# A change to a kernel

A Trainium2 kernel in raw Bass. Each change is traced through the code before it is run; then its result is given, and at the end why.

## The inputs

From the reference program:

~~~python
D_MODEL = 1024
BATCH = 1
SEQ = 1024
DEPTH = 2
CHUNK = 64
Q_BLOCK = 128
SB_HEADS = 4
SB_HEAD_DIM = 64
SB_WIDTH = SB_HEADS * SB_HEAD_DIM
SSM_HEADS = 8
SSM_HEAD_DIM = 64
SSM_WIDTH = SSM_HEADS * SSM_HEAD_DIM
SSM_GROUPS = 2
SSM_STATE = 64
SSM_CONV = 4
SSM_CONV_DIM = SSM_WIDTH + 2 * SSM_GROUPS * SSM_STATE
SC_WIDTH = 256
SC_CONV = 3
MIX_WIDTH = SB_WIDTH + SSM_WIDTH + SC_WIDTH
IN_SEGMENTS = (SB_WIDTH, SB_WIDTH, SB_WIDTH,
               SSM_WIDTH, SSM_CONV_DIM, SSM_HEADS,
               SC_WIDTH, SC_WIDTH, SC_WIDTH)
IN_WIDTH = sum(IN_SEGMENTS)
PEER_HEADS = 4
PEER_KEY_DIM = 256
PEER_NKEYS = 128
PEER_TOPK = 16
PEER_EXPERTS = PEER_NKEYS * PEER_NKEYS
TOKEN_BLOCK = 128
EPS = 1e-6
kernel_name = 'hybrid_stickbreak_ssd_shortconv_peer'
_drawn_inputs = setup_inputs
def setup_inputs(seed: int = 0) -> dict:
    key = jax.random.key(seed)
    ks = jax.random.split(key, 20)
    f32 = jnp.float32
    def nrm(k, shape, scale):
        return jax.random.normal(k, shape, f32) * scale
    dt = jnp.exp(jax.random.uniform(ks[6], (DEPTH, SSM_HEADS), f32, math.log(1e-3), math.log(1e-1)))
    return {
        'x': nrm(ks[0], (BATCH, SEQ, D_MODEL), 1.0),
        'norm1_w': 1.0 + nrm(ks[1], (DEPTH, D_MODEL), 0.05),
        'w_in': nrm(ks[2], (DEPTH, D_MODEL, IN_WIDTH), D_MODEL ** -0.5),
        'ssm_conv_w': nrm(ks[3], (DEPTH, SSM_CONV, SSM_CONV_DIM), SSM_CONV ** -0.5),
        'ssm_conv_b': nrm(ks[4], (DEPTH, SSM_CONV_DIM), 0.02),
        'ssm_dt_bias': dt + jnp.log(-jnp.expm1(-dt)),
        'ssm_A_log': jnp.log(jax.random.uniform(ks[7], (DEPTH, SSM_HEADS), f32, 1.0, 16.0)),
        'ssm_D': 1.0 + nrm(ks[8], (DEPTH, SSM_HEADS), 0.1),
        'ssm_norm_w': 1.0 + nrm(ks[9], (DEPTH, SSM_WIDTH), 0.05),
        'sc_conv_w': nrm(ks[10], (DEPTH, SC_CONV, SC_WIDTH), SC_CONV ** -0.5),
        'w_out': nrm(ks[11], (DEPTH, MIX_WIDTH, D_MODEL), MIX_WIDTH ** -0.5),
        'norm2_w': 1.0 + nrm(ks[12], (DEPTH, D_MODEL), 0.05),
        'peer_w_q': nrm(ks[13], (DEPTH, D_MODEL, PEER_HEADS * PEER_KEY_DIM), D_MODEL ** -0.5),
        'peer_sub_keys': nrm(ks[14], (DEPTH, 2, PEER_NKEYS, PEER_KEY_DIM // 2), (PEER_KEY_DIM // 2) ** -0.5),
        'peer_u': nrm(ks[15], (DEPTH, PEER_EXPERTS, D_MODEL), D_MODEL ** -0.5),
        'peer_v': nrm(ks[16], (DEPTH, PEER_EXPERTS, D_MODEL), 0.5),
        'final_norm_w': 1.0 + nrm(ks[17], (D_MODEL,), 0.05),
    }
def setup_inputs(seed=0):
    import zlib
    import numpy as np
    out = dict(_drawn_inputs(seed))
    spreads = {}
    factors = {}
    for name, (base, spread) in spreads.items():
        noise = np.random.default_rng([zlib.crc32(name.encode()), seed]).standard_normal(out[name].shape)
        drawn = base * np.exp(spread * noise) if base else spread * noise
        out[name] = jnp.asarray(drawn.astype(out[name].dtype))
    for name, factor in factors.items():
        out[name] = (out[name] * factor).astype(out[name].dtype)
    return out
~~~

## The kernel

This version passes the check below. Parts that the changes do not touch are left out, as marked.

~~~python
from contextlib import ExitStack
import concourse.bass as bass
from concourse import mybir
F32 = mybir.dt.float32
U32 = mybir.dt.uint32
ALU = mybir.AluOpType
ACT = mybir.ActivationFunctionType
AX = mybir.AxisListType.X
P = 128
D = 1024
KT = D // P
SEQ, DEPTH = 1024, 2
NB = SEQ // P
ITEMS = NB * DEPTH
IN_W = 2824
Q0, K0, V0, Z0, XBC0, DT0, SB0, SC0, SV0 = 0, 256, 512, 768, 1280, 2048, 2056, 2312, 2568
HD = 64
NH_SB, NH_SSM = 4, 8
NEXP = 16384
TOPK, PH = 16, 4
SLOTS = TOPK * PH
EPS = 1e-6
BIG = 1e30
WS = 2
CHUNKS = 2 * KT
RU, RV, RD = 2, 4, 4
GRP = 8
# ... lines 28 to 37 stand in the diff
        def ps(name, shape):
            return ctx.enter_context(nc.psum_tensor(name, shape, F32))
        def sem(name):
            return ctx.enter_context(nc.semaphore(name))
        win = sb("win", [P, KT, IN_W])
# ... lines 43 to 48 stand in the diff
        ident = sb("ident", [P, P])
        tri = sb("tri", [P, P])
        cmr = sb("cmr", [P, SEQ])
        cst = sb("cst", [P, ITEMS, 3])
        iota16 = sb("iota16", [P, TOPK])
        eps = sb("eps", [P, 1])
        kT = sb("kT", [P, 2, SEQ])
        vc = sb("vc", [P, NB, 256])
        state = sb("state", [P, 4, HD])
        pre = sb("pre", [P, 6, 3 + P])
        prod = sb("prod", [P, 2, 2 + P])
        xin = sb("xin", [P, D])
        hT = sb("hT", [P, KT, P])
# ... lines 62 to 67 stand in the diff
        dec = sb("dec", [P, 8])
        negA = sb("negA", [P, 8])
        AR = [sb(f"ar{i}", [P, D]) for i in range(6)]
        cbm = AR[5][:, 0:256].rearrange("p (g l) -> p g l", g=2)
        btok = AR[5][:, 256:384]
        scb = AR[5][:, 384:640].rearrange("p (c t) -> p c t", c=2)
        zs = AR[4][:, 512:1024]
# ... lines 75 to 91 left out
        wgt = sb("wgt", [P, SLOTS])
        uring = sb("uring", [P, RU, D])
        vring = sb("vring", [P, RV, D])
        diag = sb("diag", [P, RD, P])
# ... lines 96 to 103 stand in the diff
        s_const = sem("s_const")
        s_cst = sem("s_cst")
        s_stream = sem("s_stream")
        s_copy = sem("s_copy")
        s_out = sem("s_out")
        s_par = sem("s_par")
        s_win = [sem(f"s_win{k}") for k in range(KT)]
        s_wst = [sem(f"s_wst{k}") for k in range(WS)]
        s_wused = sem("s_wused")
        s_x = sem("s_x")
# ... lines 114 to 119 stand in the diff
        s_hist, s_qk, s_xbc, s_v, s_ez, s_evd = (sem("s_hist"), sem("s_qk"), sem("s_xbc"), sem("s_v"),
                                                 sem("s_ez"), sem("s_evd"))
        s_cpre, s_cexp, s_cT = sem("s_cpre"), sem("s_cexp"), sem("s_cT")
        s_dtr, s_sp, s_a = sem("s_dtr"), sem("s_sp"), sem("s_a")
        s_xtok, s_acs, s_eacs, s_seg, s_L, s_tok = (sem("s_xtok"), sem("s_acs"), sem("s_eacs"), sem("s_seg"),
                                                    sem("s_L"), sem("s_tok"))
        s_G, s_ydg, s_st, s_ys, s_yn, s_ynT = (sem("s_G"), sem("s_ydg"), sem("s_st"), sem("s_ys"),
                                               sem("s_yn"), sem("s_ynT"))
        s_z, s_zm, s_lg, s_cum, s_w, s_wTp, s_wT, s_pv, s_yT = (
            sem("s_z"), sem("s_zm"), sem("s_lg"), sem("s_cum"), sem("s_w"), sem("s_wTp"), sem("s_wT"),
            sem("s_pv"), sem("s_yT"))
        s_ysb = sem("s_ysb")
        s_mix, s_x2, s_xn2, s_h2, s_h2Tp, s_h2T, s_q2T, s_sc = (
            sem("s_mix"), sem("s_x2"), sem("s_xn2"), sem("s_h2"), sem("s_h2Tp"), sem("s_h2T"),
            sem("s_q2T"), sem("s_sc"))
        s_gd, s_ge, s_route = sem("s_gd"), sem("s_ge"), sem("s_route")
        s_lu = [sem(f"s_lu{k}") for k in range(RU)]
        s_lv = [sem(f"s_lv{k}") for k in range(RV)]
        s_free = sem("s_free")
        s_dot, s_gel, s_wgt, s_diag, s_vused = sem("s_dot"), sem("s_gel"), sem("s_wgt"), sem("s_diag"), sem("s_vused")
        s_vdve = sem("s_vdve")
        s_xo, s_fr, s_fin = sem("s_xo"), sem("s_fr"), sem("s_fin")
        def chain(eng, s, base):
            count = [0]
            def then(ins):
                count[0] += 1
                ins.then_inc(s, 1)
                eng.wait_ge(s, base + count[0])
            return then, count
        def wide(ap, n):
# ... lines 150 to 178 stand in the diff
                if c < KT:
                    src = w_out[bass.ds((m // NB) * D + c * P, P), :]
                else:
                    src = w_q[bass.ds((m // NB) * D + (c - KT) * P, P), :]
                sp.dma_start(wst[:, c % WS, :], src).then_inc(s_wst[c % WS], 16)
        def peer_stores(sp, n):
            sp.wait_ge(s_xo, n + 1)
            sp.sem_inc(s_fence, 1)
            sp.dma_start(stream[bass.ds((n + NB) * P, P), :], xo).then_inc(s_stream, 16)
# ... lines 188 to 243 stand in the diff
                act.wait_ge(s_zm, NH_SB * m + h + 1)
# ... lines 245 to 318 stand in the diff
            for i in range(4):
                pe.transpose(pC[:, i * P:(i + 1) * P], xbcT[:, i, :], ident[:, :])
            pe.transpose(pD[:, 0:P], xbcT[:, 4, :], ident[:, :])
            for g in range(2):
                lo = g * HD
# ... lines 324 to 337 stand in the diff
                               AR[3][:, h * HD:(h + 1) * HD], start=True, stop=True)
            mm.then_inc(s_ydg, 1)
            def scores(h):
                c, lo = h // 2, HD * (h % 2)
                for j in range(2):
# ... lines 343 to 384 stand in the diff
            mm.then_inc(s_h2Tp, 1)
# ... lines 386 to 439 stand in the diff
            s1 = AR[4][:, 256:512].rearrange("p (c t) -> p c t", c=2)
            sw = pk[:, SCW:SCW + 6].rearrange("p (j c) -> p j c", j=3)
            then(tt(s0, prod[:, :, 0:P], wide(sw[:, 0, :], P), ALU.mult))
# ... lines 443 to 467 stand in the diff
            dve.tensor_copy(btok[:, :], pD[:, 0:P])
            for g in range(2):
# ... lines 470 to 476 stand in the diff
            for g in range(2):
# ... lines 478 to 484 stand in the diff
            dve.wait_ge(s_eacs, m + 1)
            for g in range(2):
                lo = g * HD
                tt(state[lo:lo + HD, :, :], state[lo:lo + HD, :, :],
                   cd[lo:lo + HD, 4 * g:4 * g + 4, None].to_broadcast((HD, 4, HD)), ALU.mult)
            for g in range(2):
                ins = tt(h8(y)[:, 4 * g:4 * g + 4, :], (pB, pA)[g][:, 512:768].rearrange("p (h d) -> p h d", h=4),
                         wide(dts[:, 5, 4 * g:4 * g + 4], HD), ALU.mult)
            then(ins)
            for g in range(2):
                lo = g * HD
                ins = tt(state[lo:lo + HD, :, :], state[lo:lo + HD, :, :],
                         pC[lo:lo + HD, 256 * g:256 * g + 256].rearrange("p (h d) -> p h d", h=4), ALU.add)
# ... lines 498 to 504 stand in the diff
            def masked(h):
                dve.wait_ge(s_z, NH_SB * m + h + 1)
                if h >= 2:
# ... lines 508 to 538 stand in the diff
            then(dve.tensor_copy(tf[:, :, :], ti[:, :, :]))
            ht = t8[:, :, :].rearrange("p (h t) k -> p h t k", t=2)
            cand = AR[4][:, :].rearrange("p (h i j) -> p h i j", h=PH, i=TOPK)
            sq = (P, PH, TOPK, TOPK)
            for h in range(PH):
                ins = tt(cand[:, h, :, :], t8[:, 2 * h, :, None].to_broadcast((P, TOPK, TOPK)),
                         t8[:, 2 * h + 1, None, :].to_broadcast((P, TOPK, TOPK)), ALU.add)
# ... lines 546 to 555 stand in the diff
            then(ts(bab[:, 1, :], bpf, 15, None, ALU.bitwise_and))
# ... lines 557 to 563 stand in the diff
                    part = hot[:, h * TOPK:(h + 1) * TOPK, :]
                    ins = tt(part, part, tf[:, 2 * h + t, None, :].to_broadcast((P, TOPK, TOPK)), ALU.mult)
                then(ins)
# ... lines 567 to 573 left out
            tt(gateF[:, :, :], gateF[:, :, :], wide(gsum[:, 1, :], TOPK), ALU.mult).then_inc(s_route, 1)
            assert count[0] == DVE_STEPS, count
        def top16(row, dve, then, src, work, vals, idxs):
            def fenced(ins):
                then(ins)
                dve.sem_inc(s_fence, 1)
            for s, v in zip(src, vals):
                ins = dve.max(v[:, 0:8], s)
            fenced(ins)
            yield row + 1
            for s, w, v, i in zip(src, work, vals, idxs):
                dve.max_index(i[:, 0:8], v[:, 0:8], s)
                ins = dve.match_replace(w, v[:, 0:8], s, -3.0e38)
            fenced(ins)
            yield row + 2
            for w, v in zip(work, vals):
                ins = dve.max(v[:, 8:16], w)
            fenced(ins)
            yield row + 3
            for w, v, i in zip(work, vals, idxs):
                ins = dve.max_index(i[:, 8:16], v[:, 8:16], w)
# ... lines 595 to 623 left out
        def hand_over(dve, n, first):
            dve.wait_ge(s_route, n + 1)
            dve.tensor_copy(idxP[:, :], idxF[:, :])
            dve.tensor_copy(gateP[:, :], gateF[:, :, :].rearrange("p h k -> p (h k)"))
            dve.tensor_copy(xP[:, :], xin[:, :])
            dve.tensor_copy(hP[:, :], AR[1][:, :]).then_inc(s_hand, 1)
            dve.wait_ge(s_hand, n + 1)
# ... lines 631 to 652 left out
        def back_act(act, n, k, first):
            g = k // GRP
            if k % GRP == 0:
                s = slice(GRP * g, GRP * (g + 1))
                act.wait_ge(s_dot, SLOTS * n + GRP * (g + 1))
                act.activation(gel[:, s], dots[:, s], ACT.Gelu).then_inc(s_gel, 1)
            if k % RV != VD:
                r = pe_rows(k)
                act.wait_ge(s_wgt, NG * n + g + 1)
                if not (first and r < RD):
                    act.wait_ge(s_vused, NVP * n + r - RD + 1)
                act.activation(diag[:, r % RD, :], ident[:, :], ACT.Copy, scale=wgt[:, k:k + 1]).then_inc(s_diag, 1)
        def back_pe(pe, n, k):
            if k % RV != VD:
                r = pe_rows(k)
                pe.wait_ge(s_diag, NVP * n + r + 1)
                v_landed(pe, n, k)
                for j in range(2):
                    mm = pe.matmul(acc[:, j * 512:(j + 1) * 512], diag[:, r % RD, :],
                                   vring[:, k % RV, j * 512:(j + 1) * 512], start=(r == 0), stop=(r == NVP - 1))
                mm.then_inc(s_vused, 1)
        xo, fin = vring[:, 0, :], vring[:, 1, :]
        def finish_dve(dve, n):
            dve.wait_ge(s_vused, NVP * (n + 1))
            dve.wait_ge(s_vdve, NVD * (n + 1))
            dve.tensor_tensor(xo, xP[:, :], acc[:, :], ALU.add).then_inc(s_xo, 1)
            dve.wait_ge(s_xo, n + 1)
        def norm_dve(dve, n):
            dve.wait_ge(s_fr, 3 * n + 3)
            dve.scalar_tensor_tensor(out=fin, in0=xo, scalar=smP[:, 1:2], in1=fnrow[:, :],
                                     op0=ALU.mult, op1=ALU.mult).then_inc(s_fin, 1)
        def finish_act(act, n):
            act.wait_ge(s_xo, n + 1)
            act.activation(fin, xo, ACT.Square, accum_out=smP[:, 0:1]).then_inc(s_fr, 1)
            act.wait_ge(s_fr, 3 * n + 1)
            act.activation(smP[:, 1:2], smP[:, 0:1], ACT.Ln, scale=1.0 / D, bias=eps[:, 0:1]).then_inc(s_fr, 1)
            act.wait_ge(s_fr, 3 * n + 2)
            act.activation(smP[:, 1:2], smP[:, 1:2], ACT.Exp, scale=-0.5).then_inc(s_fr, 1)
        def alone(front):
            for _ in front:
                pass
        def weave(front, back, rows):
            k = 0
            for row in front:
                while k < min(row, rows):
                    back(k)
                    k += 1
            while k < rows:
                back(k)
                k += 1
# ... lines 703 to 727 stand in the diff
        def _(pool):
# ... lines 729 to 743 left out
            pool.affine_select(out=tri[:, :], in_=tri[:, :], compare_op=ALU.is_ge, fill=0.0,
                               base=0, pattern=[[1, P]], channel_multiplier=-1).then_inc(s_boot, 6)
# ... lines 746 to 749 left out
        def _(dve):
            dve.wait_ge(s_boot, 6)
            dve.tensor_scalar(cmr[:, :], cmr[:, :], -0.5, BIG, ALU.add, ALU.mult).then_inc(s_const, 1)
# ... lines 753 to 789 stand in the diff
    import concourse.bacc as bacc
    from concourse import mybir
    from concourse.bass_utils import run_bass_kernel_spmd as run
    a = {k: np.asarray(v) for k, v in inputs.items()}
    def tiles(v):
        return v.reshape(DEPTH, -1, P).transpose(0, 2, 1)
    conv = a["ssm_conv_w"].reshape(DEPTH, 4, 6, P).transpose(0, 3, 1, 2).reshape(DEPTH, P, 24)
    short = a["sc_conv_w"].reshape(DEPTH, 3, 2, P).transpose(0, 3, 1, 2).reshape(DEPTH, P, 6)
    item = np.arange(ITEMS)
    cst = np.stack([item % NB != 0, (item % NB) * P * BIG, (item // NB) * NEXP], -1).astype(np.float32)
    arrays = {
        "x": a["x"].reshape(SEQ, D),
        "w_in": a["w_in"].reshape(DEPTH, KT, P, IN_W).transpose(0, 2, 1, 3),
# ... lines 803 to 813 stand in the diff
    }
    arrays = {f"in_{k}": np.ascontiguousarray(v) for k, v in arrays.items()}
# ... lines 816 to 818 left out
    stream = nc.dram_tensor("stream", ((ITEMS + NB) * P, D), F32, kind="Internal").ap()
# ... lines 820 to 823 left out
~~~

## The check

Each version is built for the chip and then run in the instruction-level simulator with its race detector on. The run must end, and the outputs must be finite and agree with the reference within bounds. A version can fail by a data race, a semaphore race, a deadlock, NaN or inf, wrong values, a read of memory that it has not written, or a refusal by the build. The simulator fills memory that was never written with NaN and refuses most reads of bytes that still belong to an earlier tile.

## Change 1, to the kernel above

~~~diff
--- before.py
+++ after.py
@@ -28,10 +28,12 @@
 NG = SLOTS // GRP
 VD = RV - 1
 NVD, NVP = SLOTS // RV, SLOTS // RV * (RV - 1)
-CW, CB, SCW, N1, SNW, PKW = 0, 24, 30, 36, 44, 48
-DVE_STEPS = 58
-ACT_STEPS = 19
-def build(nc, x, w_in, w_out, w_q, keys, pk_in, rows_in, norm2, fnorm, cst_in, peer_u, peer_v, stream, out):
+CW, CB, SCW, SNW, PKW = 0, 24, 30, 36, 40
+HS = 5
+EARLY_DVE, EARLY_ACT = 1, 3
+DVE_STEPS = 53
+ACT_STEPS = 16
+def build(nc, x, w_in, w_out, w_q, keys, pk_in, rows_in, norm2, fnorm, norm1, cst_in, peer_u, peer_v, stream, out):
     with ExitStack() as ctx:
         def sb(name, shape, dt=F32):
             return ctx.enter_context(nc.sbuf_tensor(name, shape, dt))
@@ -43,6 +45,7 @@
         wst = sb("wst", [P, WS, D])
         keysT = sb("keysT", [P, 2, P])
         pk = sb("pk", [P, PKW])
+        n1 = sb("n1", [P, KT])
         rows = sb("rows", [P, 24])
         n2row = sb("n2row", [P, D])
         fnrow = sb("fnrow", [P, D])
@@ -62,6 +65,7 @@
         qT = sb("qT", [P, 2, P])
         xbcT = sb("xbcT", [P, 6, P])
         cur = sb("cur", [P, 3])
+        keep = sb("keep", [P, 1])
         sm = sb("sm", [P, 16])
         dts = sb("dts", [P, 6, 8])
         cd = sb("cd", [P, 8])
@@ -96,8 +100,8 @@
         smP = sb("smP", [P, 4])
         pA = ps("pA", [P, D])
         pB = ps("pB", [P, D])
-        pC = ps("pC", [P, 512])
-        pD = ps("pD", [P, 512])
+        pCD = ps("pCD", [P, D])
+        pC, pD = pCD[:, 0:512], pCD[:, 512:1024]
         acc = ps("acc", [P, D])
         s_boot = sem("s_boot")
         s_tri = sem("s_tri")
@@ -114,6 +118,8 @@
         s_hand = sem("s_hand")
         s_dve = sem("s_dve")
         s_act = sem("s_act")
+        s_dve_e, s_act_e = sem("s_dve_e"), sem("s_act_e")
+        s_xe, s_n1 = sem("s_xe"), sem("s_n1")
         s_fence = sem("s_fence")
         s_ss1, s_xn, s_hTp, s_hTr = sem("s_ss1"), sem("s_xn"), sem("s_hTp"), sem("s_hTr")
         s_proj = sem("s_proj")
@@ -150,29 +156,35 @@
             return ap[:, :, None].to_broadcast((P, ap.shape[1], n))
         def wcols(a, j):
             return win[:, a, j:j + P]
-        def load_layer(sp, layer):
+        def load_w_in(sp, layer):
             if layer:
                 sp.wait_ge(s_proj, 6 * NB)
+                sp.wait_ge(s_hTr, NB)
+            sp.dma_start(n1[:, :], norm1[layer]).then_inc(s_n1, 16)
             for k in range(KT):
                 sp.dma_start(win[:, k, :], w_in[layer, :, k, :]).then_inc(s_win[k], 16)
+        def load_small(sp, layer):
             if layer:
                 sp.wait_ge(s_route, NB)
             sp.dma_start(keysT[:, :, :], keys[layer]).then_inc(s_par, 16)
             sp.dma_start(pk[:, :], pk_in[layer]).then_inc(s_par, 16)
             sp.dma_start(rows[:, :], rows_in[layer:layer + 1, :].to_broadcast((P, 24))).then_inc(s_par, 16)
             sp.dma_start(n2row[:, :], norm2[layer:layer + 1, :].to_broadcast((P, D))).then_inc(s_par, 16)
-        def mix_loads(sp, m, layer):
-            if layer is None:
-                sp.dma_start(xin[:, :], x[0:P, :]).then_inc(s_x, 16)
-            else:
-                if layer:
-                    sp.wait_ge(s_stream, 16 * (m - NB + 1))
-                    sp.sem_inc(s_fence, 1)
-                sp.wait_ge(s_hand, m)
+        def load_x_residual(sp, m):
+            sp.wait_ge(s_hand, m)
+            sp.sem_inc(s_fence, 1)
+            sp.dma_start(xin[:, :], stream[bass.ds(m * P, P), :]).then_inc(s_x, 16)
+        def load_x_norm(sp, m, layer):
+            if layer:
+                sp.wait_ge(s_stream, 16 * (m - NB + 1))
                 sp.sem_inc(s_fence, 1)
-                sp.dma_start(xin[:, :], stream[bass.ds(m * P, P), :]).then_inc(s_x, 16)
-        def mix_weights(sp, m, first):
+            sp.wait_ge(s_h2, m)
+            sp.sem_inc(s_fence, 1)
+            sp.dma_start(AR[0][:, :], stream[bass.ds(m * P, P), :]).then_inc(s_xe, 16)
+        def mix_weights(sp, m, first, next_layer):
             for c in range(CHUNKS):
+                if c == KT + 3 and next_layer is not None:
+                    load_x_norm(sp, m + 1, next_layer)
                 if not (first and c < WS):
                     sp.wait_ge(s_wused, m * CHUNKS + c - WS + 1)
                     sp.sem_inc(s_fence, 1)
@@ -188,56 +200,62 @@
             sp.wait_ge(s_fin, n + 1)
             sp.sem_inc(s_fence, 1)
             sp.dma_start(out[bass.ds((n % NB) * P, P), :], fin).then_inc(s_out, 16)
-        def mix_act(act, m):
-            then, count = chain(act, s_act, m * ACT_STEPS)
-            def root(col, total, width):
-                then(act.activation(sm[:, col:col + 1], total, ACT.Ln, scale=1.0 / width, bias=eps[:, 0:1]))
-                then(act.activation(sm[:, col:col + 1], sm[:, col:col + 1], ACT.Exp, scale=-0.5))
-            act.wait_ge(s_x, 16 * m + 16)
-            then(act.activation(AR[0][:, :], xin[:, :], ACT.Square, accum_out=sm[:, 0:1]))
-            root(1, sm[:, 0:1], D)
-            act.activation(AR[0][:, :], xin[:, :], ACT.Copy, scale=sm[:, 1:2]).then_inc(s_xn, 1)
-            yield 0
+        def root(act, then, col, total, width):
+            then(act.activation(sm[:, col:col + 1], total, ACT.Ln, scale=1.0 / width, bias=eps[:, 0:1]))
+            then(act.activation(sm[:, col:col + 1], sm[:, col:col + 1], ACT.Exp, scale=-0.5))
+        def early_norm_act(act, m):
+            then, count = chain(act, s_act_e, m * EARLY_ACT)
+            act.wait_ge(s_xe, 16 * m + 16)
+            then(act.activation(pCD[:, :], AR[0][:, :], ACT.Square, accum_out=sm[:, 0:1]))
+            root(act, then, 1, sm[:, 0:1], D)
+            act.activation(AR[0][:, :], AR[0][:, :], ACT.Copy, scale=sm[:, 1:2]).then_inc(s_xn, 1)
+            assert count[0] == EARLY_ACT, count
+        def early_act(act, m):
+            yield 52
             act.wait_ge(s_proj, 6 * m + 1)
             act.activation(qT[:, :, :], pC[:, 0:256].rearrange("p (c t) -> p c t", c=2), ACT.Copy,
                            scale=HD ** -0.5).then_inc(s_qk, 1)
             act.activation(kT[:, :, bass.ds((m % NB) * P, P)], pC[:, 256:512].rearrange("p (c t) -> p c t", c=2),
                            ACT.Copy).then_inc(s_qk, 1)
+            yield 56
             act.wait_ge(s_hist, m + 1)
             act.wait_ge(s_proj, 6 * m + 2)
             act.activation(pre[:, 0:4, 3:3 + P], pD[:, :].rearrange("p (c t) -> p c t", c=4),
                            ACT.Copy).then_inc(s_xbc, 1)
+            yield 60
             act.wait_ge(s_proj, 6 * m + 3)
-            act.activation(pre[:, 4:6, 3:3 + P], pB[:, 0:256].rearrange("p (c t) -> p c t", c=2),
+            act.activation(pre[:, 4:6, 3:3 + P], pA[:, 0:256].rearrange("p (c t) -> p c t", c=2),
                            ACT.Copy).then_inc(s_xbc, 1)
-            act.activation(prod[:, :, 2:2 + P], pB[:, 256:512].rearrange("p (c t) -> p c t", c=2),
+            act.activation(prod[:, :, 2:2 + P], pA[:, 256:512].rearrange("p (c t) -> p c t", c=2),
                            ACT.Copy).then_inc(s_xbc, 1)
-            yield 3
-            act.wait_ge(s_cpre, m + 1)
-            act.activation(AR[1][:, 0:768], AR[0][:, 0:768], ACT.Exp, scale=-1.0).then_inc(s_cexp, 1)
-            yield 7
+        def mix_act(act, m, early_next):
+            then, count = chain(act, s_act, m * ACT_STEPS)
+            yield 0
             act.wait_ge(s_proj, 6 * m + 5)
-            act.activation(dts[:, 0, :], pA[:, 256:264], ACT.Copy)
+            act.activation(dts[:, 0, :], pB[:, 256:264], ACT.Copy)
             act.sem_inc(s_fence, 1)
-            act.activation(vc[:, bass.ds(m % NB, 1), :].rearrange("p a c -> p (a c)"), pA[:, 0:256],
+            act.activation(vc[:, bass.ds(m % NB, 1), :].rearrange("p a c -> p (a c)"), pB[:, 0:256],
                            ACT.Copy).then_inc(s_v, 1)
             act.wait_ge(s_dtr, m + 1)
             then(act.activation(dts[:, 1, :], dts[:, 0, :], ACT.Abs))
             then(act.activation(dts[:, 1, :], dts[:, 1, :], ACT.Exp, scale=-1.0))
             act.activation(negA[:, :], rows[:, 8:16], ACT.Exp)
             act.activation(dts[:, 1, :], dts[:, 1, :], ACT.Ln, bias=1.0).then_inc(s_sp, 1)
-            yield 11
             act.wait_ge(s_proj, 6 * m + 6)
-            act.activation(zs[:, :], pA[:, 512:1024], ACT.Exp, scale=-1.0).then_inc(s_ez, 1)
-            yield 13
+            act.activation(zs[:, :], pB[:, 512:1024], ACT.Silu).then_inc(s_ez, 1)
+            act.wait_ge(s_cpre, m + 1)
+            for i in range(6):
+                ins = act.activation(xbcT[:, i, :], AR[0][:, i * P:(i + 1) * P], ACT.Silu,
+                                     bias=pk[:, CB + i:CB + i + 1])
+            ins.then_inc(s_cT, 1)
             act.wait_ge(s_seg, m + 1)
             act.activation(dts[:, 5, :], dts[:, 4, :], ACT.Exp)
             act.activation(cd[:, :], cd[:, :], ACT.Exp).then_inc(s_eacs, 1)
             act.activation(AR[2][:, :], AR[2][:, :], ACT.Exp).then_inc(s_L, 1)
-            yield 16
+            yield 4
             act.wait_ge(s_ys, m + 1)
             then(act.activation(AR[1][:, 0:512], AR[0][:, 0:512], ACT.Square, accum_out=sm[:, 2:3]))
-            root(3, sm[:, 2:3], 512)
+            root(act, then, 3, sm[:, 2:3], 512)
             act.activation(AR[0][:, 0:512], AR[0][:, 0:512], ACT.Copy, scale=sm[:, 3:4]).then_inc(s_yn, 1)
             def log_part(h):
                 zm, lg = AR[h % 2], AR[2 + h % 2]
@@ -245,74 +263,83 @@
                 then(act.activation(lg[:, :], zm[:, :], ACT.Abs))
                 then(act.activation(lg[:, :], lg[:, :], ACT.Exp, scale=-1.0))
                 act.activation(lg[:, :], lg[:, :], ACT.Ln, bias=1.0).then_inc(s_lg, 1)
-            yield 18
+            yield 6
             log_part(0)
             for h in range(NH_SB):
-                yield 19 + 3 * h
+                yield 9 + HS * h
                 act.wait_ge(s_cum, NH_SB * m + h + 1)
                 act.activation(AR[h % 2][:, :], AR[h % 2][:, :], ACT.Exp).then_inc(s_w, 1)
-                yield 20 + 3 * h
+                yield 10 + HS * h
                 if h + 1 < NH_SB:
                     log_part(h + 1)
-                yield 21 + 3 * h
+                yield 11 + HS * h
                 act.wait_ge(s_wTp, NH_SB * m + h + 1)
                 act.activation(AR[5][:, :], pB[:, :], ACT.Copy).then_inc(s_wT, 1)
-            yield 31
+            yield 12 + HS * 3
             act.wait_ge(s_pv, NH_SB * (m + 1))
             act.activation(hT[:, 0:2, :], pC[:, 0:256].rearrange("p (c t) -> p c t", c=2),
                            ACT.Copy).then_inc(s_ysb, 1)
-            yield 37
+            yield 36
             act.wait_ge(s_x2, m + 1)
             then(act.activation(AR[0][:, :], xin[:, :], ACT.Square, accum_out=sm[:, 4:5]))
-            root(5, sm[:, 4:5], D)
+            root(act, then, 5, sm[:, 4:5], D)
             act.activation(AR[0][:, :], xin[:, :], ACT.Copy, scale=sm[:, 5:6]).then_inc(s_xn2, 1)
             yield 38
             act.wait_ge(s_h2Tp, m + 1)
             act.activation(hT[:, :, :], pB[:, :].rearrange("p (c t) -> p c t", c=KT), ACT.Copy).then_inc(s_h2T, 1)
-            yield 47
+            yield 42
+            if early_next:
+                early_norm_act(act, m + 1)
+            yield 46
             act.wait_ge(s_wused, CHUNKS * m + CHUNKS)
             act.activation(AR[2][:, :], pA[:, :], ACT.Copy).then_inc(s_q2T, 1)
+            if early_next:
+                yield from early_act(act, m + 1)
             yield SLOTS
             act.wait_ge(s_gd, m + 1)
             act.activation(gateF[:, :, :], gateF[:, :, :], ACT.Exp).then_inc(s_ge, 1)
             assert count[0] == ACT_STEPS, count
-        def mix_pe(pe, m):
+        def early_pe(pe, m):
+            yield 47
             pe.wait_ge(s_xn, m + 1)
             for k in range(KT):
                 mm = pe.transpose(pA[:, k * P:(k + 1) * P], AR[0][:, k * P:(k + 1) * P], ident[:, :])
             mm.then_inc(s_hTp, 1)
+            yield 48
             pe.wait_ge(s_hTr, m + 1)
             for k in range(KT):
                 pe.wait_ge(s_win[k], 16 * (m // NB) + 16)
-            def tiles(bank, cols, row=0):
+            banks = ((pC, [Q0, Q0 + P, K0, K0 + P]),
+                     (pD, [XBC0 + P * i for i in range(4)]),
+                     (pA[:, 0:512], [XBC0 + 4 * P, XBC0 + 5 * P, SC0, SC0 + P]),
+                     (pA[:, 512:1024], [SB0, SB0 + P, SV0, SV0 + P]))
+            for b, (bank, cols) in enumerate(banks):
                 for i, c0 in enumerate(cols):
-                    yield row + i if row else 0
+                    yield 48 + 4 * b + i
                     for k in range(KT):
                         mm = pe.matmul(bank[:, i * P:(i + 1) * P], wcols(k, c0), hT[:, k, :],
                                        start=(k == 0), stop=(k == KT - 1))
                 mm.then_inc(s_proj, 1)
-            yield from tiles(pC[:, :], [Q0, Q0 + P, K0, K0 + P])
-            yield from tiles(pD[:, :], [XBC0 + P * i for i in range(4)])
-            yield from tiles(pB[:, 0:512], [XBC0 + 4 * P, XBC0 + 5 * P, SC0, SC0 + P])
-            yield from tiles(pB[:, 512:1024], [SB0, SB0 + P, SV0, SV0 + P], 1)
-            for c0, width, at, row in ((V0, 256, 0, 4), (DT0, 8, 256, 6), (Z0, 512, 512, 6)):
+        def mix_pe(pe, m, first, early_next):
+            yield 0
+            if not first:
+                pe.wait_ge(s_hand, m)
+            for c0, width, at in ((V0, 256, 0), (DT0, 8, 256), (Z0, 512, 512)):
                 for k in range(KT):
-                    yield row + width * k // 1024
-                    mm = pe.matmul(pA[:, at:at + width], hT[:, k, :], win[:, k, c0:c0 + width],
+                    mm = pe.matmul(pB[:, at:at + width], hT[:, k, :], win[:, k, c0:c0 + width],
                                    start=(k == 0), stop=(k == KT - 1))
                 if c0 != V0:
                     mm.then_inc(s_proj, 1)
-            yield 11
             pe.wait_ge(s_a, m + 1)
             pe.wait_ge(s_v, m + 1)
-            pe.wait_ge(s_evd, m + 1)
+            pe.wait_ge(s_ez, m + 1)
             pe.wait_ge(s_xbc, 3 * m + 3)
             pe.matmul(pD[:, 384:392], tri[:, :], dts[:, 3, :], start=True, stop=True)
             for h in range(NH_SSM):
                 mm = pe.matmul(pA[:, h * P:(h + 1) * P], dts[:, 3, h:h + 1].to_broadcast((P, P)), tri[:, :],
                                start=True, stop=True)
             mm.then_inc(s_acs, 1)
-            yield 12
+            yield 1
             pe.wait_ge(s_cT, m + 1)
             pe.wait_ge(s_seg, m + 1)
             pe.wait_ge(s_qk, 2 * m + 2)
@@ -324,14 +351,14 @@
                 mm = pe.matmul((pD, pA)[g][:, P:2 * P], xbcT[lo:lo + HD, 4, :], xbcT[lo:lo + HD, 5, :],
                                start=True, stop=True)
             mm.then_inc(s_xtok, 1)
-            yield 13
+            yield 2
             pe.wait_ge(s_tok, m + 1)
             for g in range(2):
                 lo = g * HD
                 pe.matmul((pB, pA)[g][:, 512:768], xbcT[lo:lo + HD, 5, :],
                           state[lo:lo + HD, :, :].rearrange("p h d -> p (h d)"), start=True, stop=True)
             pe.matmul(pC[:, :], btok[:, :], AR[4][:, 0:512], start=True, stop=True).then_inc(s_ydg, 1)
-            yield 14
+            yield 3
             pe.wait_ge(s_G, m + 1)
             for h in range(NH_SSM):
                 mm = pe.matmul(pB[:, h * HD:(h + 1) * HD], AR[2][:, h * P:(h + 1) * P],
@@ -343,42 +370,42 @@
                     mm = pe.matmul(pA[:, j * 512:(j + 1) * 512], qT[lo:lo + HD, c, :],
                                    kT[lo:lo + HD, c, j * 512:(j + 1) * 512], start=True, stop=True)
                 mm.then_inc(s_z, 1)
-            yield 15
+            yield 4
             pe.wait_ge(s_st, m + 1)
             scores(0)
-            yield 17
+            yield 6
             pe.wait_ge(s_yn, m + 1)
             for i in range(4):
                 mm = pe.transpose(pD[:, i * P:(i + 1) * P], AR[0][:, i * P:(i + 1) * P], ident[:, :])
             mm.then_inc(s_ynT, 1)
             for h in range(NH_SB):
                 c, lo = h // 2, HD * (h % 2)
-                yield 17 + 3 * h
+                yield 7 + HS * h
                 if h + 1 < NH_SB:
                     pe.wait_ge(s_zm, NH_SB * m + h + 1)
                     scores(h + 1)
-                yield 18 + 3 * h
+                yield 9 + HS * h
                 pe.wait_ge(s_w, NH_SB * m + h + 1)
                 for j in range(NB):
                     mm = pe.transpose(pB[:, j * P:(j + 1) * P], AR[h % 2][:, j * P:(j + 1) * P], ident[:, :])
                 mm.then_inc(s_wTp, 1)
-                yield 19 + 3 * h
+                yield 11 + HS * h
                 pe.wait_ge(s_wT, NH_SB * m + h + 1)
                 for j in range(NB):
                     mm = pe.matmul(pC[lo:lo + HD, c * P:(c + 1) * P], vc[:, j, h * HD:(h + 1) * HD],
                                    AR[5][:, j * P:(j + 1) * P], start=(j == 0), stop=(j == NB - 1))
                 mm.then_inc(s_pv, 1)
-            yield 28
+            yield 12 + HS * 3
             pe.wait_ge(s_ysb, m + 1)
             pe.wait_ge(s_yT, m + 1)
             for c in range(KT):
-                yield 28 + c
+                yield 27 + c
                 pe.wait_ge(s_wst[c % WS], 16 * (m * (CHUNKS // WS) + c // WS + 1))
                 for j in range(2):
                     mm = pe.matmul(pA[:, j * 512:(j + 1) * 512], hT[:, c, :],
                                    wst[:, c % WS, j * 512:(j + 1) * 512], start=(c == 0), stop=(c == KT - 1))
                 mm.then_inc(s_wused, 1)
-            yield 37
+            yield 36
             pe.wait_ge(s_h2, m + 1)
             for k in range(KT):
                 mm = pe.transpose(pB[:, k * P:(k + 1) * P], AR[1][:, k * P:(k + 1) * P], ident[:, :])
@@ -386,54 +413,56 @@
             pe.wait_ge(s_h2T, m + 1)
             for j in range(KT):
                 c = KT + j
-                yield 38 + j
+                yield 37 + j
                 pe.wait_ge(s_wst[c % WS], 16 * (m * (CHUNKS // WS) + c // WS + 1))
                 for k in range(KT):
                     mm = pe.matmul(pA[:, j * P:(j + 1) * P], wst[:, c % WS, k * P:(k + 1) * P], hT[:, k, :],
                                    start=(k == 0), stop=(k == KT - 1))
                 mm.then_inc(s_wused, 1)
-            yield 47
+            yield 46
             pe.wait_ge(s_q2T, m + 1)
             for j in range(KT):
                 mm = pe.matmul(pB[:, j * P:(j + 1) * P], AR[2][:, j * P:(j + 1) * P], keysT[:, j % 2, :],
                                start=True, stop=True)
             mm.then_inc(s_sc, 1)
-        def mix_dve(dve, m):
+            if early_next:
+                yield from early_pe(pe, m + 1)
+        def early_dve(dve, m):
+            then, count = chain(dve, s_dve_e, m * EARLY_DVE)
+            ts = dve.tensor_scalar
+            then(ts(keep[:, :], cst[:, bass.ds(m, 1), 0], 1.0, None, ALU.mult))
+            ts(state[:, :, :], state[:, :, :], keep[:, 0:1], None, ALU.mult)
+            ts(prod[:, :, 0:2], prod[:, :, P:P + 2], keep[:, 0:1], None, ALU.mult)
+            ts(pre[:, :, 0:3], pre[:, :, P:P + 3], keep[:, 0:1], None, ALU.mult).then_inc(s_hist, 1)
+            dve.wait_ge(s_n1, 16 * (m // NB) + 16)
+            dve.wait_ge(s_hTp, m + 1)
+            dve.tensor_tensor(hT[:, :, :], pA[:, :].rearrange("p (c t) -> p c t", c=KT), wide(n1[:, :], P),
+                              ALU.mult).then_inc(s_hTr, 1)
+            assert count[0] == EARLY_DVE, count
+        def mix_dve(dve, m, early_next):
             then, count = chain(dve, s_dve, m * DVE_STEPS)
             tt, ts, stt = dve.tensor_tensor, dve.tensor_scalar, dve.scalar_tensor_tensor
             then(ts(cur[:, :], cst[:, bass.ds(m, 1), :].rearrange("p a c -> p (a c)"), 1.0, None, ALU.mult))
-            keep, qoff, first_expert = cur[:, 0:1], cur[:, 1:2], cur[:, 2:3]
-            ts(state[:, :, :], state[:, :, :], keep, None, ALU.mult)
-            ts(prod[:, :, 0:2], prod[:, :, P:P + 2], keep, None, ALU.mult)
-            ts(pre[:, :, 0:3], pre[:, :, P:P + 3], keep, None, ALU.mult).then_inc(s_hist, 1)
+            qoff, first_expert = cur[:, 1:2], cur[:, 2:3]
             dve.wait_ge(s_par, 64 * (m // NB) + 64)
-            yield 2
-            dve.wait_ge(s_hTp, m + 1)
-            tt(hT[:, :, :], pA[:, :].rearrange("p (c t) -> p c t", c=KT), wide(pk[:, N1:N1 + KT], P),
-               ALU.mult).then_inc(s_hTr, 1)
+            dve.wait_ge(s_xbc, 3 * m + 3)
+            dve.wait_ge(s_proj, 6 * m + 4)
+            dve.tensor_copy(scb[:, :, :], pA[:, 512:768].rearrange("p (c t) -> p c t", c=2))
+            then(tt(prod[:, :, 2:2 + P], prod[:, :, 2:2 + P], pA[:, 768:1024].rearrange("p (c t) -> p c t", c=2),
+                    ALU.mult))
             c0 = AR[0][:, 0:768].rearrange("p (c t) -> p c t", c=6)
             c1 = AR[1][:, 0:768].rearrange("p (c t) -> p c t", c=6)
             cw = pk[:, CW:CW + 24].rearrange("p (j c) -> p j c", j=4)
-            yield 9
-            dve.wait_ge(s_xbc, 3 * m + 3)
             then(tt(c0, pre[:, :, 0:P], wide(cw[:, 0, :], P), ALU.mult))
             for j in range(1, 4):
-                then(tt(c1, pre[:, :, j:j + P], wide(cw[:, j, :], P), ALU.mult))
-                then(tt(c0, c0, c1, ALU.add))
-                yield 9 + j
-            tt(c0, c0, wide(pk[:, CB:CB + 6], P), ALU.add).then_inc(s_cpre, 1)
-            yield 13
-            dve.wait_ge(s_proj, 6 * m + 4)
-            dve.tensor_copy(scb[:, :, :], pB[:, 512:768].rearrange("p (c t) -> p c t", c=2))
-            then(tt(prod[:, :, 2:2 + P], prod[:, :, 2:2 + P], pB[:, 768:1024].rearrange("p (c t) -> p c t", c=2),
-                    ALU.mult))
-            yield 14
-            dve.wait_ge(s_cexp, m + 1)
-            then(ts(c1, c1, 1.0, None, ALU.add))
-            then(dve.reciprocal(c1, c1))
-            yield 15
-            tt(xbcT[:, :, :], c0, c1, ALU.mult).then_inc(s_cT, 1)
-            yield 16
+                yield j
+                ins = tt(c1, pre[:, :, j:j + P], wide(cw[:, j, :], P), ALU.mult)
+                then(ins)
+                ins = tt(c0, c0, c1, ALU.add)
+                if j < 3:
+                    then(ins)
+            ins.then_inc(s_cpre, 1)
+            yield 5
             dve.wait_ge(s_v, m + 1)
             tt(dts[:, 0, :], dts[:, 0, :], rows[:, 0:8], ALU.add).then_inc(s_dtr, 1)
             s0 = AR[4][:, 0:256].rearrange("p (c t) -> p c t", c=2)
@@ -443,25 +472,21 @@
             for j in range(1, 3):
                 then(tt(s1, prod[:, :, j:j + P], wide(sw[:, j, :], P), ALU.mult))
                 then(tt(s0, s0, s1, ALU.add))
-            yield 17
+            yield 7
             dve.wait_ge(s_sp, m + 1)
             then(stt(out=dts[:, 2, :], in0=dts[:, 0, :], scalar=0.0, in1=dts[:, 1, :], op0=ALU.max, op1=ALU.add))
             stt(out=dts[:, 3, :], in0=dts[:, 2, :], scalar=-1.0, in1=negA[:, :], op0=ALU.mult,
                 op1=ALU.mult).then_inc(s_a, 1)
-            yield 19
-            dve.wait_ge(s_ez, m + 1)
-            then(ts(zs[:, :], zs[:, :], 1.0, None, ALU.add))
-            then(dve.reciprocal(zs[:, :], zs[:, :]))
-            tt(zs[:, :], zs[:, :], pA[:, 512:1024], ALU.mult).then_inc(s_evd, 1)
+            yield 8
+            dve.wait_ge(s_proj, 6 * m + 6)
             then(tt(hT[:, 6:8, :], s0, scb[:, :, :], ALU.mult))
-            yield 20
             dve.wait_ge(s_acs, m + 1)
             dve.tensor_copy(cd[:, :], pA[:, P - 1:D:P])
             then(dve.tensor_copy(dts[:, 4, :], pD[:, 384:392]))
             L = AR[2][:, :].rearrange("p (h l) -> p h l", h=NH_SSM)
             then(tt(L, pA[:, :].rearrange("p (h l) -> p h l", h=NH_SSM), wide(dts[:, 4, :], P), ALU.subtract))
             ts(AR[2][:, :], AR[2][:, :], 0.0, None, ALU.min).then_inc(s_seg, 1)
-            yield 22
+            yield 10
             xt, xd, xdd = AR[3][:, 512:1024], AR[3][:, 0:512], AR[4][:, 0:512]
             h8 = lambda ap: ap.rearrange("p (h d) -> p h d", h=NH_SSM)
             dve.wait_ge(s_xtok, m + 1)
@@ -470,7 +495,7 @@
                 tt(cbm[:, g, :], (pD, pA)[g][:, P:2 * P], tri[:, :], ALU.mult)
             then(dve.tensor_copy(xt, pC[:, :]))
             then(tt(h8(xd), h8(xt), wide(dts[:, 2, :], HD), ALU.mult))
-            yield 22
+            yield 10
             dve.wait_ge(s_L, m + 1)
             then(dve.tensor_copy(dec[:, :], AR[2][:, P - 1:D:P]))
             tt(h8(xdd), h8(xd), wide(dec[:, :], HD), ALU.mult).then_inc(s_tok, 1)
@@ -478,7 +503,7 @@
                 half = L[:, 4 * g:4 * g + 4, :]
                 ins = tt(half, half, cbm[:, g:g + 1, :].to_broadcast((P, 4, P)), ALU.mult)
             ins.then_inc(s_G, 1)
-            yield 23
+            yield 12
             y = AR[0][:, 0:512]
             tmp = AR[1][:, 0:512]
             dve.wait_ge(s_ydg, 2 * m + 1)
@@ -498,7 +523,7 @@
             ins.then_inc(s_st, 1)
             then(tt(h8(tmp), h8(xt), wide(rows[:, 16:24], HD), ALU.mult))
             then(tt(y, y, tmp, ALU.add))
-            yield 24
+            yield 13
             dve.wait_ge(s_ydg, 2 * m + 2)
             then(tt(y, y, pB[:, 0:512], ALU.add))
             tt(y, y, zs[:, :], ALU.mult).then_inc(s_ys, 1)
@@ -508,31 +533,34 @@
                     dve.wait_ge(s_wTp, NH_SB * m + h - 1)
                 stt(out=AR[h % 2][:, :], in0=cmr[:, :], scalar=qoff, in1=pA[:, :], op0=ALU.add,
                     op1=ALU.min).then_inc(s_zm, 1)
-            yield 26
+            yield 15
             dve.wait_ge(s_ynT, m + 1)
+            masked(0)
             tt(hT[:, 2:6, :], pD[:, :].rearrange("p (c t) -> p c t", c=4), wide(pk[:, SNW:SNW + 4], P),
                ALU.mult).then_inc(s_yT, 1)
-            masked(0)
             for h in range(NH_SB):
                 zm, lg, cum = AR[h % 2], AR[2 + h % 2], AR[4]
-                yield 27 + 3 * h
+                yield 17 + HS * h
                 dve.wait_ge(s_lg, NH_SB * m + h + 1)
                 then(stt(out=lg[:, :], in0=zm[:, :], scalar=0.0, in1=lg[:, :], op0=ALU.max, op1=ALU.add))
-                yield 28 + 3 * h
+                yield 18 + HS * h
                 then(dve.tensor_tensor_scan(cum[:, ::-1], lg[:, ::-1], lg[:, ::-1], 0.0, ALU.add, ALU.bypass))
                 tt(zm[:, :], zm[:, :], cum[:, :], ALU.subtract).then_inc(s_cum, 1)
-                yield 29 + 3 * h
+                yield 19 + HS * h
                 if h + 1 < NH_SB:
                     masked(h + 1)
-            yield 45
+            yield 44
             dve.wait_ge(s_wused, CHUNKS * m + KT)
             tt(xin[:, :], xin[:, :], pA[:, :], ALU.add).then_inc(s_x2, 1)
-            yield 46
+            yield 45
             dve.wait_ge(s_xn2, m + 1)
             tt(AR[1][:, :], AR[0][:, :], n2row[:, :], ALU.mult).then_inc(s_h2, 1)
-            yield 56
+            yield 55
             dve.wait_ge(s_sc, m + 1)
             dve.sem_inc(s_fence, 1)
+            if early_next:
+                yield 56
+                early_dve(dve, m + 1)
             pl = [pB[:, j * P:(j + 1) * P] for j in range(8)]
             wk = [AR[3][:, j * P:(j + 1) * P] for j in range(8)]
             yield from top16(57, dve, then, pl, wk, [t8[:, j, :] for j in range(8)], [ti[:, j, :] for j in range(8)])
@@ -546,10 +574,10 @@
             then(ins)
             dve.sem_inc(s_fence, 1)
             n2 = TOPK * TOPK
-            yield from top16(SLOTS - 1, dve, then, [AR[4][:, h * n2:(h + 1) * n2] for h in range(PH)],
+            yield from top16(62, dve, then, [AR[4][:, h * n2:(h + 1) * n2] for h in range(PH)],
                   [AR[5][:, h * n2:(h + 1) * n2] for h in range(PH)],
                   [bv[:, h, :] for h in range(PH)], [bp[:, h, :] for h in range(PH)])
-            yield 68
+            yield 67
             tt(gateF[:, :, :], bv[:, :, :], bv[:, :, 0:1].to_broadcast((P, PH, TOPK)), ALU.subtract).then_inc(s_gd, 1)
             bpf = bp[:, :, :].rearrange("p h k -> p (h k)")
             ts(bab[:, 0, :], bpf, 4, None, ALU.logical_shift_right)
@@ -557,7 +585,7 @@
             then(dve.tensor_copy(baf[:, :, :], bab[:, :, :]))
             hot = AR[3][:, :].rearrange("p (s i) -> p s i", s=SLOTS)
             for t in range(2):
-                yield 70 + t
+                yield 68 + t
                 then(tt(hot, wide(baf[:, t, :], TOPK), iota16[:, None, :].to_broadcast((P, SLOTS, TOPK)),
                         ALU.is_equal))
                 for h in range(PH):
@@ -703,25 +731,28 @@
         block = ctx.enter_context(nc.Block())
         @block.sync
         def _(sp):
-            mix_loads(sp, 0, None)
+            sp.dma_start(AR[0][:, :], x[0:P, :]).then_inc(s_xe, 16)
+            load_w_in(sp, 0)
+            sp.dma_start(xin[:, :], x[0:P, :]).then_inc(s_x, 16)
             sp.dma_start(cst[:, :, :], cst_in[:, :, :]).then_inc(s_cst, 16)
-            load_layer(sp, 0)
+            load_small(sp, 0)
             sp.dma_start(fnrow[:, :], fnorm[0:1, :].to_broadcast((P, D))).then_inc(s_cst, 16)
-            sp.wait_ge(s_boot, 6)
             sp.dma_start(stream[0:SEQ, :], x[:, :]).then_inc(s_copy, 16)
             sp.wait_ge(s_copy, 16)
-            mix_weights(sp, 0, True)
-            for layer in range(DEPTH):
-                with sp.Fori(layer * NB, (layer + 1) * NB - 1) as n:
-                    mix_loads(sp, n + 1, layer)
-                    mix_weights(sp, n + 1, False)
-                    peer_stores(sp, n)
-                last = (layer + 1) * NB - 1
-                if layer + 1 < DEPTH:
-                    load_layer(sp, layer + 1)
-                    mix_loads(sp, last + 1, layer + 1)
-                    mix_weights(sp, last + 1, False)
-                peer_stores(sp, last)
+            mix_weights(sp, 0, True, 0)
+            def item(n, next_layer):
+                load_x_residual(sp, n + 1)
+                mix_weights(sp, n + 1, False, next_layer)
+                peer_stores(sp, n)
+            with sp.Fori(0, NB - 2) as n:
+                item(n, 0)
+            load_w_in(sp, 1)
+            item(NB - 2, 1)
+            load_small(sp, 1)
+            with sp.Fori(NB - 1, ITEMS - 2) as n:
+                item(n, 1)
+            item(ITEMS - 2, None)
+            peer_stores(sp, ITEMS - 1)
             sp.wait_ge(s_stream, 16 * ITEMS)
             sp.wait_ge(s_out, 16 * ITEMS)
         @block.gpsimd
@@ -753,37 +784,43 @@
             dve.wait_ge(s_const, 1)
             dve.wait_ge(s_cst, 32)
             last = SLOTS + GRP + 1
-            alone(mix_dve(dve, 0))
-            hand_over(dve, 0, True)
-            weave(mix_dve(dve, 1), lambda k: back_dve(dve, 0, k), last)
-            finish_dve(dve, 0)
-            hand_over(dve, 1, False)
-            norm_dve(dve, 0)
-            with dve.Fori(1, ITEMS - 1) as n:
-                weave(mix_dve(dve, n + 1), lambda k: back_dve(dve, n, k), last)
+            def item(n, early_next):
+                weave(mix_dve(dve, n + 1, early_next), lambda k: back_dve(dve, n, k), last)
                 finish_dve(dve, n)
                 hand_over(dve, n + 1, False)
                 norm_dve(dve, n)
+            early_dve(dve, 0)
+            alone(mix_dve(dve, 0, True))
+            hand_over(dve, 0, True)
+            item(0, True)
+            with dve.Fori(1, ITEMS - 2) as n:
+                item(n, True)
+            item(ITEMS - 2, False)
             weave((), lambda k: back_dve(dve, ITEMS - 1, k), last)
             finish_dve(dve, ITEMS - 1)
             norm_dve(dve, ITEMS - 1)
         @block.scalar
         def _(act):
+            def item(n, first, front):
+                weave(front, lambda k: back_act(act, n, k, first), SLOTS)
+                finish_act(act, n)
             act.wait_ge(s_boot, 6)
-            alone(mix_act(act, 0))
-            weave(mix_act(act, 1), lambda k: back_act(act, 0, k, True), SLOTS)
-            finish_act(act, 0)
-            with act.Fori(1, ITEMS - 1) as n:
-                weave(mix_act(act, n + 1), lambda k: back_act(act, n, k, False), SLOTS)
-                finish_act(act, n)
-            weave((), lambda k: back_act(act, ITEMS - 1, k, False), SLOTS)
-            finish_act(act, ITEMS - 1)
+            early_norm_act(act, 0)
+            alone(early_act(act, 0))
+            alone(mix_act(act, 0, True))
+            item(0, True, mix_act(act, 1, True))
+            with act.Fori(1, ITEMS - 2) as n:
+                item(n, False, mix_act(act, n + 1, True))
+            item(ITEMS - 2, False, mix_act(act, ITEMS - 1, False))
+            item(ITEMS - 1, False, ())
         @block.tensor
         def _(pe):
             pe.wait_ge(s_boot, 6)
-            alone(mix_pe(pe, 0))
-            with pe.Fori(0, ITEMS - 1) as n:
-                weave(mix_pe(pe, n + 1), lambda k: back_pe(pe, n, k), SLOTS)
+            alone(early_pe(pe, 0))
+            alone(mix_pe(pe, 0, True, True))
+            with pe.Fori(0, ITEMS - 2) as n:
+                weave(mix_pe(pe, n + 1, False, True), lambda k: back_pe(pe, n, k), SLOTS)
+            weave(mix_pe(pe, ITEMS - 1, False, False), lambda k: back_pe(pe, ITEMS - 2, k), SLOTS)
             weave((), lambda k: back_pe(pe, ITEMS - 1, k), SLOTS)
 def kernel(**inputs):
     import numpy as np
@@ -803,11 +840,11 @@
         "w_out": a["w_out"].reshape(DEPTH * D, D),
         "w_q": a["peer_w_q"].reshape(DEPTH, KT, P, KT, P).transpose(0, 3, 2, 1, 4).reshape(DEPTH * D, D),
         "keys": a["peer_sub_keys"].transpose(0, 3, 1, 2),
-        "pk": np.concatenate([conv, tiles(a["ssm_conv_b"]), short, tiles(a["norm1_w"]),
-                              tiles(a["ssm_norm_w"])], -1),
+        "pk": np.concatenate([conv, tiles(a["ssm_conv_b"]), short, tiles(a["ssm_norm_w"])], -1),
         "rows": np.concatenate([a["ssm_dt_bias"], a["ssm_A_log"], a["ssm_D"]], -1),
         "norm2": a["norm2_w"],
         "fnorm": a["final_norm_w"].reshape(1, D),
+        "norm1": tiles(a["norm1_w"]),
         "cst": np.broadcast_to(cst, (P, ITEMS, 3)),
         "peer_u": a["peer_u"].reshape(DEPTH * NEXP, D),
         "peer_v": a["peer_v"].reshape(DEPTH * NEXP, D),
~~~

### Trace

1. Hunks in order.
   - Constants: `N1` leaves `pk`. `EARLY_DVE, EARLY_ACT = 1, 3` are new; the step counts become 53 and 16.
   - SBUF: new `n1` and `keep`.
   - PSUM: `pCD` replaces `pC` and `pD`, which become its halves.
   - Semaphores: new `s_dve_e`, `s_act_e`, `s_xe`, `s_n1`.
   - SP: split into `load_w_in`, `load_small`, `load_x_residual` (xin, `s_x`) and `load_x_norm` (AR[0], `s_xe`).
   - ACT: an early norm for item m+1, evictions from pA, and Silu for z and the convolution.
   - PE: `early_pe` does four projection banks; V, DT and Z go to pB.
   - DVE: `early_dve` makes the history and hT; the reciprocal chains are gone.
   - Drivers and host arrays: re-split to match.

2. PSUM space: pA 2 banks, pB 2, pCD 2, acc 2, which is 8 of 8. SBUF grows by about 36 bytes per partition and `pk` shrinks by 32, so no sum is needed.

3. Step counts. DVE loses two `then` calls for zs, two for the c1 add and reciprocal, and one because the last c0 add now goes to `s_cpre`. 58-5=53. ACT loses the Square and the two root steps: 19-3=16, and these three match EARLY_ACT. `early_dve` has one `then`. The asserts hold.

4. SP loop bounds. The old code ran `Fori(layer*NB, (layer+1)*NB-1)` and then handled `last` itself, so the end is exclusive. New: n=0..5, then 6, then 7..13, then 14, then the store of 15. That makes 16 stores and residual loads 1..15. Norm loads: `mix_weights(0)` loads item 1, item(n) loads n+2, and item 13 loads 15. All are present.

5. Does `load_w_in(sp, 1)` deadlock? It waits `s_proj` >= 48 and `s_hTr` >= 8. Item 7's four early banks are made in the weave of n=5, from AR[0] loaded inside `mix_weights(6)`. DT and Z come at row 0 of the weave of n=6 after `s_hand` >= 7, which follows the finish of item 5, and nothing there needs a later SP DMA. 4 early + 2 late = 6 per item, so 48 is reached. All readers of win and n1 are then done. `early_pe(8)` waits `s_win` >= 32 and `early_dve(8)` waits `s_n1` >= 32.

6. `load_small(1)` waits `s_route` >= 8, after item 7's last use of pk, rows, keysT and n2row. Item 8 on DVE waits `s_par` >= 128. ACT reads `pk` as bias after `s_cpre`, and `rows` after `s_dtr`; both follow that DVE wait.

7. AR[0] as DMA target. `load_x_norm(m+1)` waits `s_h2` >= m+1, the multiply that last reads AR[0]. At c=11 the SP does not stall progress, since c=10 already needed chunk 8 used, which is after h2. ACT waits `act.wait_ge(s_xe, 16 * m + 16)`, normalises in place and raises `s_xn`; PE transposes and raises `s_hTp`; DVE waits it before `c0` is written. For block 8 the wait is `s_stream` >= 16, store 0. Whether the boot code on Pool touches AR[0] is in lines left out.

8. `act.activation(pCD[:, :], AR[0][:, :], ACT.Square, ...)` writes fp32 over pC and pD. The last pC reader is ACT's own ysb copy. The last pD reader is the DVE multiply before `s_yT`, which precedes `s_x2`, already waited by ACT. PE's next write there follows `s_xn` and `s_hTr`. No bank collision.

9. pA and pB. Early transposes into pA follow `s_q2T`; projections into pA follow `s_hTr`. ACT reads pA 0:512 after `s_proj` 6m+3 while PE writes columns 512:1024, the other bank. PE writes pB for V only after `pe.wait_ge(s_hand, m)`, past the top16 reads. pB 0:512 receives DT and V while ACT waits 6m+5. Z goes to bank 2 of pB, ACT reads bank 1. Then PE waits `s_ez`, and `s_xbc` before pA is rewritten. DVE's reads of pA 512:1024 precede `s_a`, which PE awaits.

10. History and hT. `early_dve` runs after the `s_sc` wait, so the q matmuls reading hT are complete. `keep` is produced with a wait. ACT writes `pre` and `prod` after `s_hist`. zs written by ACT reaches DVE through `s_ez`, PE and `s_acs`.

11. Row skew. DVE runs `early_dve` at row 56; PE waits `s_hTr` at row 48, needing diag up to k=47, and ACT is past row 46 heading for 52. At k=48 ACT needs 56 dots; DVE has done back rows 0..55. ACT's waits at 52, 56 and 60 follow PE banks completed at rows 51, 55 and 59. No cycle appears in the printed lines.

12. The residual load. It writes `sp.dma_start(xin[:, :], stream[...]).then_inc(s_x, 16)`. Who waits on `s_x`? The removed ACT line `act.wait_ge(s_x, 16 * m + 16)` was the printed wait. In the new code ACT waits `s_xe` instead, for AR[0]. The first touch of xin in item m is DVE: `dve.wait_ge(s_wused, CHUNKS * m + KT)` and then `tt(xin[:, :], xin[:, :], pA[:, :], ALU.add)`. The sections of `mix_dve` before it wait `s_dve` (through `then`), `s_par`, `s_xbc`, `s_proj`, `s_v`, `s_sp`, `s_acs`, `s_xtok`, `s_L`, `s_eacs`, `s_ydg`, `s_z`, `s_wTp`, `s_ynT`, `s_lg`; none names `s_x`. `mix_pe` and `mix_act` do not either.

13. Can another path order it? `s_wused` rests on PE waiting `s_wst`, the completion of weight DMAs issued after the xin DMA on the same SP queue. The Trainium skill's DMA page says completion is not FIFO per issuing engine and that same queue placement does not replace waiting on the earlier DMA's completion semaphore. Its strongly ordered increment would probably protect two 16-engine transfers on silicon, but that is no semaphore edge from the xin write. SP never waits `s_x` itself. For m=0 the same holds: xin from `x[0:P, :]`, `s_x` to 16, then the unguarded add. Every item has it.

14. Would values be wrong first? The add comes long after the load, so timing would give right values; the fault is the missing order. The unprinted `back_dve` and Pool lines could wait on `s_x`, but item 0 on DVE runs `alone`, without `back_dve`.

15. Weighing. Loops, counts, banks and the AR[0] reuse close. The one fault found is certain on any schedule: the DMA write of xin and the DVE read and write of xin have no wait on the DMA's completion. The forecast is a data race on `xin`, first at item 0. The doubt left is whether the detector credits queue order between DMAs.

Verdict before the run: it fails with a data race (chance of passing: 10 in 100).

### Result

The version passed the check.

## Why change 1 passed

A near version failed with a data race:

~~~text
RaceCondition: Single-core race (core 0)
WRITE(ar0) without proper synchronization with prior op WRITE(ar0) which is DVE instruction #48, but this WRITE is only synchronized with DVE instructions through #47.
Prior Instruction I-2165 : DVE TensorTensor wait:S[s_dve]>=24 out=[dt.float32@ar0_set:[[1024, 128], [1, 512]]] in=[dt.float32@ar0_set:[[1024, 128], [1, 512]], dt.float32@ar4_set+512:[[1024, 128], [1, 512]]] op=AluOpType.mult  update:S[s_ys]++1
[cut]
~~~

From that version to this one:

~~~diff
--- before.py
+++ after.py
@@ -535,6 +535,6 @@
                     op1=ALU.min).then_inc(s_zm, 1)
             yield 15
+            dve.wait_ge(s_ynT, m + 1)
             masked(0)
-            dve.wait_ge(s_ynT, m + 1)
             tt(hT[:, 2:6, :], pD[:, :].rearrange("p (c t) -> p c t", c=4), wide(pk[:, SNW:SNW + 4], P),
                ALU.mult).then_inc(s_yT, 1)
~~~

The narrow place is `masked(0)`, which the change moves ahead of the multiply that raises `s_yT`. It writes all of AR[0]. Columns 0:512 of it pass from DVE, `tt(y, y, zs[:, :], ALU.mult).then_inc(s_ys, 1)`, to ACT, which waits `s_ys`, squares and scales AR[0] and raises `s_yn`, and then to the PE transposes that raise `s_ynT`. `dve.wait_ge(s_ynT, m + 1)` stands before `masked(0)`, so the whole chain is over when AR[0] is overwritten.

In the near version that wait stood after `masked(0)`. Its message names the DVE write of `ar0` with `update:S[s_ys]++1` as instruction #48 and says the new write is ordered only through #47. The new writer is not printed, but is likely `masked(0)`. The rule comes from the message: even between two DVE instructions an overwrite needs a wait or an explicit drain that covers the earlier write.

The add into `xin` has no `s_x` wait in the printed path. It waits `s_wused`, which PE raises after a full `s_wst` of a later SP DMA. Both transfers span 128 partitions, so by the Trainium skill's DMA page each uses 16 engines, and each increment lands after that engine's earlier writes. The run raised no race there; how the checker orders it is not shown.

On a chip. No chip run of this version is shown, and a pass in the simulator leaves that open.

The trace in hindsight. The forecast was wrong. Step 13 went wrong. It found the path from the `xin` load through `s_wst` and `s_wused` to the add, noted the strongly ordered increment, and then dismissed it as "no semaphore edge". The page's warning about completion concerns a later DMA on fewer engines; here `xin` and `wst[:, c % WS, :]` are both [128, 1024], and PE waits for the full 16. Its ban on relying on a queue concerns a DMA issued without a wait, while DVE here does wait on a chain that starts at a completion semaphore. Steps 14 and 15 then treated the fault as certain; step 12 had established only the absence of an `s_x` wait, which is true of the printed lines.

No step visited the moved `masked(0)`. Step 7 followed AR[0] only as the norm DMA's target. The printed order `dve.wait_ge(s_ynT, m + 1)`, then `masked(0)`, would have closed that risk through `s_ys`, `s_yn` and `s_ynT`. The other counts hold on recount.

To carry over. When a write to a reused buffer moves up within an engine's stream, check that the wait covering its last writers and readers still precedes it. When a DMA's own wait disappears, compare engine counts before rejecting a full wait on a later DMA on the same queue.
